# A change to a kernel

A Trainium2 kernel in raw Bass. Each change is traced through the code before it is run; then its result is given, and at the end why.

## The inputs

From the reference program:

~~~python
D_MODEL = 1024
BATCH = 1
SEQ = 256
DEPTH = 2
HEAD_DIM = 64
BRANCH_WIDTH = D_MODEL
N_BRANCH = 3
SSM_INNER = BRANCH_WIDTH
SSM_HEAD_DIM = 64
SSM_HEADS = SSM_INNER // SSM_HEAD_DIM
SSM_GROUPS = 4
SSM_HEADS_PER_GROUP = SSM_HEADS // SSM_GROUPS
SSM_STATE = 128
SSM_CONV_DIM = SSM_INNER + 2 * SSM_GROUPS * SSM_STATE
CONV_WIDTH = 4
SSD_CHUNK = 128
SWA_HEADS = BRANCH_WIDTH // HEAD_DIM
SWA_KV_HEADS = 4
SWA_GROUP = SWA_HEADS // SWA_KV_HEADS
SWA_WINDOW = 128
SWA_BLOCK = 128
FOX_HEADS = BRANCH_WIDTH // HEAD_DIM
FOX_BLOCK = 128
ROPE_THETA = 10000.0
NORM_EPS = 1e-6
IN_SIZES = (SSM_CONV_DIM, SSM_INNER, SSM_HEADS,
            SWA_HEADS * HEAD_DIM, SWA_KV_HEADS * HEAD_DIM, SWA_KV_HEADS * HEAD_DIM, BRANCH_WIDTH,
            FOX_HEADS * HEAD_DIM, FOX_HEADS * HEAD_DIM, FOX_HEADS * HEAD_DIM, FOX_HEADS, BRANCH_WIDTH,
            N_BRANCH * D_MODEL)
N_IN = sum(IN_SIZES)
CTX_LEN = 256
GRID_W = 64
N_Q_HEADS = 8
N_KV_HEADS = 2
WINDOW = 128
N_MOD = 6
def setup_inputs(seed=0):
    out = dict(first_inputs(seed))
    for name, value in second_inputs(seed + 1).items():
        if name != "x":
            out[name + "_2"] = value
    return out
def setup_inputs(seed=0):
    import zlib
    import numpy as np
    out = dict(_drawn_inputs(seed))
    spreads = {}
    factors = {'conv_b': 5.548,
     'sinks': 8.0,
     'ctx_2': 3.284,
     'norm_mix_2': 8.0,
     'norm_ffn_2': 6.566,
     'attn_sink_2': 8.0,
     'pool_scale_2': 8.0}
    for name, (base, spread) in spreads.items():
        noise = np.random.default_rng([zlib.crc32(name.encode()), seed]).standard_normal(out[name].shape)
        drawn = base * np.exp(spread * noise) if base else spread * noise
        out[name] = __import__('jax').numpy.asarray(drawn.astype(out[name].dtype))
    for name, factor in factors.items():
        out[name] = (out[name] * factor).astype(out[name].dtype)
    return out
~~~

## The kernel

This version passes the check below. Parts that the changes do not touch are left out, as marked.

~~~python
from contextlib import ExitStack
import numpy as np
import concourse.bass as bass
from concourse import mybir
F = mybir.dt.float32
R = mybir.dt.float32r
ACT = mybir.ActivationFunctionType
ALU = mybir.AluOpType
AX = mybir.AxisListType
NR = 3
NS = 3
CH = 2048
L = 2
# ... lines 14 to 24 left out
SWA_PERM = head_cols(swa_heads())
LAT_PERM = head_cols([0, 4, 1, 5, 2, 6, 3, 7])
O_XBC, O_ZA, O_DT, O_QB, O_KB, O_VB, O_ZB, O_QC, O_KC, O_VC, O_F, O_ZC, O_G = (
    int(v) for v in np.cumsum([0, 2048, 1024, 16, 1024, 256, 256, 1024, 1024, 1024, 1024, 16, 1024]))
VEC = {}
# ... lines 30 to 34 left out
CONST = {}
# ... lines 36 to 42 left out
class Core:
# ... lines 44 to 59 left out
    def inc(self, eng, fn, sem, by):
        self.n[sem] = self.n.get(sem, 0) + by
        self.q[eng].append(("op", fn, sem, by))
        return (sem, self.n[sem])
    def op(self, eng, fn, *toks, link=True):
        self.wait(eng, toks)
        if link and self.n.get(eng, 0):
            self.wait(eng, [(eng, self.n[eng])])
        return self.inc(eng, fn, eng, 1)
# ... lines 69 to 84 left out
def tt(out, a, b, op):
    return lambda e: e.tensor_tensor(out, a, b, op)
def stt(out, a, s, b, o0, o1):
    return lambda e: e.scalar_tensor_tensor(out=out, in0=a, scalar=s, in1=b, op0=o0, op1=o1)
def ts(out, a, s1, s2, o0, o1=None):
    if o1 is None:
        return lambda e: e.tensor_scalar(out, a, s1, None, o0)
    return lambda e: e.tensor_scalar(out, a, s1, s2, o0, o1)
def act(out, a, f, **k):
    return lambda e: e.activation(out, a, f, **k)
# ... lines 95 to 125 left out
class Weights:
    def __init__(self, K, plan, aps):
        self.K, self.plan, self.aps = K, plan, aps
# ... lines 129 to 135 left out
    def advance(self, i):
        K, a = self.K, self.aps
        n = len(self.plan)
        going = True
        while going:
# ... lines 141 to 150 left out
            if self.split < self.dmad and self.split <= i + NS - 1:
# ... lines 152 to 158 left out
                elif self.sowner[self.sidx % NS] is None:
# ... lines 160 to 165 left out
                    lo = K.op("g" if kind == "mod" else "v", tt(a["lo"][s][:, 0:w], a["raw"][r][:, 0:w], a["hi"][s][:, 0:w].bitcast(F),
# ... lines 167 to 175 left out
    def get(self, kind, w, fn):
# ... lines 177 to 181 left out
        t, s, _ = self.ready[i]
        return i, s, (t if isinstance(t, list) else [t])
    def done(self, i, tok):
        if self.plan is None:
            return
        _, s, sp = self.ready[i]
        if sp is None:
            self.rawfree[i % NR] = [tok]
            self.rawowner[i % NR] = None
        else:
            self.sfree[sp] = [tok]
            self.sowner[sp] = None
        self.advance(i + 1)
def wcols(name, idx, cols, rows=None):
    def fn(inp):
        m = inp[name][idx]
        m = m[rows] if rows is not None else m
        m = m[:, cols]
        return m.reshape(-1, 128, m.shape[1]).transpose(1, 0, 2).reshape(128, -1)
    return fn
def small_cols(l):
    def fn(inp):
        m = inp["w_in"][l]
# ... lines 205 to 208 left out
    return fn
def program(K, W, T):
    gr, sr = Ring(T["gb"]), Ring(T["sb"])
    V, C1, C2 = T["V"], T["C1"], T["C2"]
    X, RB, A, B = T["X"], T["RB"], T["A"], T["B"]
# ... lines 214 to 216 left out
    def c1(n, a=0, b=None):
        o, w = CONST[n]
        return C1[:, o + a:o + (w if b is None else b)]
    def c2(n, a=0, b=None):
        o, w = CONST2[n]
        return C2[:, o + a:o + (w if b is None else b)]
# ... lines 223 to 226 left out
    turn = [0, 0]
    def mod_turn():
        turn[0] += 1
        if turn[1] and turn[0] % turn[1] == 0:
            some_mods(1)
    def tick():
        for g in list(side):
            try:
                next(g)
            except StopIteration:
                side.remove(g)
    def drain():
        while side:
            tick()
    def later(f):
        def g():
            yield
            f()
        side.append(g())
    def staggered(makers, starts):
        t, live, makers = 0, [], list(zip(starts, makers))
        while live or makers:
# ... lines 249 to 253 left out
                except StopIteration:
                    live.remove(g)
            t += 1
# ... lines 257 to 267 stand in the diff
            b = gr.get()
            ms = list(range(m0, min(nm, m0 + per)))
            mms = []
            for j, m in enumerate(ms):
                o = b.t[:, j * tw:(j + 1) * tw]
                for k in range(nkt):
                    if callable(wt) and m == 0:
                        if mms:
                            K.run(mms, rd, b.free)
                            mms = []
                        K.wait("p", [wt(k)])
                    h_, l_ = hi[:, k, m * 128:(m + 1) * 128], lo[:, k, m * 128:(m + 1) * 128]
# ... lines 280 to 293 stand in the diff
            o = b.t[:, j * nc:(j + 1) * nc]
            for k in range(nkt):
                if callable(wt) and j == 0:
# ... lines 297 to 299 left out
                    K.wait("p", [wt(k)])
                h_, l_ = hi[:, k, c0:c0 + nc], lo[:, k, c0:c0 + nc]
                xh_, xl_ = xh(k)[:, tb * 128:(tb + 1) * 128], xl(k)[:, tb * 128:(tb + 1) * 128]
                mms += [MM(o, xh_, h_, k == 0, False), MM(o, xl_, h_, False, False),
                        MM(o, xh_, l_, False, k == nkt - 1)]
        return K.mm(mms, rd, None if callable(wt) else wt, b.free)
    def split_act(t, hi, lo, *w):
        h = K.op("a", act(hi, t, ACT.Copy), *w)
        return [h, K.op("v", tt(lo, t, hi.bitcast(F), ALU.subtract), h, *w)]
# ... lines 309 to 312 left out
    state = dict(sqw=None, sqt={})
# ... lines 314 to 316 left out
    t_cond = K.op("a", act(C4[:, :, 0, :], cond, ACT.Copy))
    t_cond = K.op("v", tt(C4[:, :, 1, :], cond, C4[:, :, 0, :].bitcast(F), ALU.subtract), t_cond)
    t_mod = []
    def mod_chunk(l, c):
        i, s, rd = chunk("mod", CH, wcols("w_mod_2", l, np.arange(c * 256, c * 256 + 256)))
        parts = [T[q][s][:, :].rearrange("p (k c) -> p k c", k=8) for q in ("hi", "lo")]
        b = gr.get()
        t = K.mm([MM(b.t[0:4, 0:256], C4[:, k, :, :].rearrange("p q c -> p (q c)"), q[:, k, :],
                     k == 0 and q is parts[0], k == 7 and q is parts[1]) for k in range(8) for q in parts],
                 rd, t_cond, b.free)
        W.done(i, t)
        e = K.op("a", act(T["MT"][:, :], b.t[0:4, 0:256], ACT.Copy), t, state.get("mtr"), link=False)
        release(b, e)
        def turned():
            yield
            b = gr.get()
            t = K.mm([TR(b.t[:, 4 * m:4 * m + 4], T["MT"][:, m * 128:(m + 1) * 128], ident[0:4, 0:4]) for m in range(2)],
                     e, b.free)
            state["mtr"] = t
            o = MOD[:, l * 96 + 4 * c:l * 96 + 4 * c + 4].rearrange("p (m c) -> p m c", m=2)
            ps = b.t[:, 0:8].rearrange("p (m q c) -> p m q c", m=2, q=2)
            K.op("v", tt(o, ps[:, :, 1, :], bc(vec("b_mod", l * 48 + 2 * c, 2), 2), ALU.add), t, link=False)
            v = K.op("v", tt(o, o, ps[:, :, 0, :], ALU.add))
            release(b, v)
            t_mod[:] = [v]
        side.append(turned())
    mods = [(l, c) for l in range(L) for c in range(24)]
    def some_mods(n):
        for _ in range(n):
            if mods:
                mod_chunk(*mods.pop(0))
    def squares(xs, tw, wt, c0=0):
        acc = T["SQA"][:, c0:c0 + tw]
        t = None
        for k in range(8):
            o = acc if k == 0 else T["SQ"][:, (k % 2) * 512:(k % 2) * 512 + tw]
            a_ = K.op("a", act(o, xs(k), ACT.Square), wt(k), state["sqw"] if k == 0 else None,
                      state["sqt"].get(k - 2), [("v", K.n["v"])] if k in (1, 2) and K.n.get("v") else None)
            if k:
                t = K.op("v", tt(acc, acc, o, ALU.add), a_, t)
                state["sqt"][k] = t
            if k % 2:
                yield
        state["sqt"] = {}
        state["sq"] = t
    def rstd(tw):
# ... lines 363 to 366 left out
        e = K.op("a", act(rs, b.t[:, 0:tw], ACT.Sqrt, scale=1.0 / 1024, bias=vec("small", 4)), tk,
# ... lines 368 to 370 left out
    def norm(xs, scale, shift, H, Lo, tw, war):
        rs, r = rstd(tw)
        out = []
        if shift is None:
            nt = [T["NT"][:, c * 512:c * 512 + 512].rearrange("p (k t) -> p k t", k=2) for c in range(2)]
            his = []
            for c in range(5):
                if c < 4:
                    o = nt[c % 2]
                    for k in range(2):
                        t = K.op("v", stt(o[:, k, :], xs(2 * c + k), scale(2 * c + k, 0), rs, ALU.mult, ALU.mult), r,
                                 out[2 * c - 4] if c > 1 else None, link=False)
                    his.append(K.op("a", act(H(2 * c, 2), o, ACT.Copy), t, war, link=False))
                if c:
                    h = his[c - 1]
                    v = K.op("v", tt(Lo(2 * c - 2, 2), nt[(c - 1) % 2], H(2 * c - 2, 2).bitcast(F), ALU.subtract), h, war,
                             link=False)
                    out += [[h, v]] * 2
# ... lines 389 to 410 stand in the diff
    def Aa(o, n):
        return A[:, o:o + n]
    XC = Aa(0, 4096).rearrange("p (m t) -> p m t", m=16)
# ... lines 414 to 417 left out
    QC = Ba(0, 2048).rearrange("p (m t) -> p m t", m=8)
    KC = Ba(2048, 2048).rearrange("p (m t) -> p m t", m=8)
    VC = Ba(4096, 2048).rearrange("p (b c) -> p b c", b=2)
    MG = QC
    HH = RB[:, 0:2048].rearrange("p (k t) -> p k t", k=8)
    HL = RB[:, 2048:4096].rearrange("p (k t) -> p k t", k=8)
    YH = RB[:, 4096:6144].rearrange("p (k t) -> p k t", k=8)
    YL = RB[:, 6144:8192].rearrange("p (k t) -> p k t", k=8)
    hh, hl = (lambda k: HH[:, k, :]), (lambda k: HL[:, k, :])
    yh, yl = (lambda k: YH[:, k, :]), (lambda k: YL[:, k, :])
    hh2, hl2 = (lambda k, n: HH[:, k:k + n, :]), (lambda k, n: HL[:, k:k + n, :])
# ... lines 429 to 434 left out
    def evac_copy(dst, eng="a", war=()):
        def f(ms, b, tok):
            o = dst(ms)
            n = len(ms)
            src = b[:, 0:n * 256].rearrange("p (m t) -> p m t", m=n)
            if eng == "a":
                return [K.op("a", act(o, src, ACT.Copy), tok, *war)]
            return [K.op("v", cp(o, src), tok, *war)]
        return f
    def attn_group(g, Qt, Kt, Vt, t0, t1, prep, add0, add1, sinks, out, w, PT, key):
        wt = None
        if prep:
            wt = prep()
            yield
            yield
# ... lines 450 to 452 left out
        for z, b in ((0, b1), (1, b2)):
            r = slice(64 * z, 64 * z + 64)
# ... lines 455 to 459 left out
        mx, nm, sm, ri, es = (base[:, 8 * i:8 * i + 8] for i in range(5))
        ps0 = b0.t[:, :].rearrange("p (h c) -> p h c", h=4)
        e0 = K.op("v", stt(t0, ps0, 0.125, add0, ALU.mult, ALU.add), p0, wt, st)
        release(b0, e0)
        for b, i in ((b1, 0), (b2, 1)):
            ps = b.t[:, :].rearrange("p (h c) -> p h c", h=2)
            e1 = K.op("v", stt(t1[:, 2 * i:2 * i + 2, :], ps, 0.125, add1[:, 2 * i:2 * i + 2, :], ALU.mult, ALU.add),
# ... lines 467 to 470 left out
        if sinks is not None:
# ... lines 472 to 518 left out
    def small(l, wt):
        i, s, rd = chunk("split", 1024, small_cols(l))
        hi = T["hi"][s][:, 0:1024].rearrange("p (k c) -> p k c", k=8)
        lo = T["lo"][s][:, 0:1024].rearrange("p (k c) -> p k c", k=8)
# ... lines 523 to 527 left out
        tok = K.mm(mms, rd, wt, b.free)
# ... lines 529 to 531 left out
        bias = V[0:64, VEC["small"][0] + l:VEC["small"][0] + l + 1]
# ... lines 533 to 573 left out
    def fox(l, w):
        BC = Aa(4096, 1024).rearrange("p (h t) -> p h t", h=4)
        PT = Ba(6144, 1536).rearrange("p (h c) -> p h c", h=4)
        def group(g):
# ... lines 578 to 580 left out
            def prep():
# ... lines 582 to 586 left out
                a_ = K.op("g", tt(t0, bc(cq[0], 128), BC[:, :, 0:128], ALU.subtract), bt, col, pr, state["xcfree"])
# ... lines 588 to 599 left out
    def swa(l, w):
# ... lines 601 to 603 left out
        def group(g):
# ... lines 605 to 611 left out
            def vt(kb, hd):
                o_ = (2 * (g // 2) + hd % 2) * 64
# ... lines 614 to 617 left out
    def ssm(l, w):
# ... lines 619 to 621 left out
        for _ in range(2):
# ... lines 623 to 628 left out
        def group(g):
# ... lines 630 to 633 left out
            wt = [w, state["foxdone"], pr]
# ... lines 635 to 644 left out
            e1 = K.op("a", act(CB, cb.t[:, 0:256].rearrange("p (c t) -> p c t", c=2), ACT.Copy), t, wt, link=False)
            e2 = K.op("a", act(BT, cb.t[:, 256:384], ACT.Copy), t, link=False)
# ... lines 647 to 652 left out
            for c in range(2):
                e3 = K.op("v", tt(XD[:, c], xt4[:, c], bc(dtc[c], 64), ALU.mult), t2, wt, col, link=False)
            release(xt, e3)
            yield
            ds = SM[:, 32 + 4 * (g % 2):36 + 4 * (g % 2)]
            K.op("v", tt(ds, AB[:, :, 127], acc[0], ALU.subtract), bt)
            f1 = K.op("v", ts(ds, ds, 0.0, None, ALU.min))
            CE = regs["ce"].rearrange("p (h t) -> p h t", h=4)
            x1_ = K.op("a", act(CE, AB[:, :, 128:256], ACT.Exp), bt, wt, link=False)
            f2 = K.op("a", act(ds, ds, ACT.Exp), f1)
            for c in range(2):
                K.op("v", tt(AB[:, :, c * 128:(c + 1) * 128], AB[:, :, c * 128:(c + 1) * 128], bc(acc[c], 128),
                             ALU.subtract), x1_, link=False)
            m1_ = K.op("v", ts(AB, AB, 0.0, None, ALU.min))
            m2_ = K.op("a", act(AB, AB, ACT.Exp), m1_)
            yield
# ... lines 669 to 674 left out
            yield
            sb = sr.get()
            t3 = K.mm([MM(sb.t[:, 0:256], BT, regs["xs"], True, True)], e2, f3, sb.free)
            s1 = K.op("a", act(regs["st"], sb.t[:, 0:256], ACT.Copy), t3, wt)
            release(sb, s1)
            yield
            yb = sr.get()
            mms = []
            for hd in range(4):
                r = slice(64 * (hd % 2), 64 * (hd % 2) + 64)
# ... lines 685 to 689 left out
            for m in range(2):
                y = K.op("v", stt(XC[:, 2 * g + m, :], XC[:, 2 * g + m, :], vec("dskip", l * 8 + 2 * g + m),
                                  yb.t[:, m * 256:(m + 1) * 256], ALU.mult, ALU.add), py)
# ... lines 693 to 697 left out
    def zgate(l, off, perm, Y, ytok, dst):
        for c in range(4):
            cols = off + (perm[c * 256:c * 256 + 256] if perm is not None else np.arange(c * 256, c * 256 + 256))
            def evac(ms, b, tok, c=c):
                z = T["Z"][:, (c % 2) * 512:(c % 2) * 512 + 512].rearrange("p (m t) -> p m t", m=2)
                t = K.op("a", act(z, b[:, :].rearrange("p (m t) -> p m t", m=2), ACT.Silu), tok, state.get(("z", c % 2)))
                y = Y[:, 2 * c:2 * c + 2, :]
                v = K.op("v", tt(y, y, z, ALU.mult), t, ytok())
                state[("z", c % 2)] = v
# ... lines 707 to 713 stand in the diff
            def eg(ms, b, tok):
                t = None
                for m in range(2):
                    t = K.op("a", act(G[:, m, :], b[:, m * 256:(m + 1) * 256], ACT.Sigmoid,
                                      bias=vec("gate_b", (l * 3 + i) * 8 + 2 * c + m)), tok, state.get(("G", c % 2)),
# ... lines 719 to 725 stand in the diff
            def ep(ms, b, tok):
                ps = b[:, :].rearrange("p (m t) -> p m t", m=2)
                mg = MG[:, 2 * c:2 * c + 2, :]
                if first:
                    v = K.op("v", tt(mg, ps, G, ALU.mult), tok, toks[c], ytoks(), link=False)
                    r = v
                else:
                    r = K.op("v", tt(G, ps, G, ALU.mult), tok, toks[c], link=False)
                    v = K.op("v", tt(mg, mg, G, ALU.add), r)
# ... lines 735 to 741 stand in the diff
        gate(1)
        for c in range(4):
# ... lines 744 to 749 stand in the diff
        raw_ = flat.rearrange("p (m t) -> p m t", t=256)
        t = K.op("a", act(raw_, ps, ACT.Copy), tok, state.get("t1a"), state.get("t1b"), state.get(("rope", p)), link=False)
        def rest():
            b = sr.get()
            pm = K.mm([MM(b.t[:, :], c1(cosn), flat, True, True)], t, b.free)
            cs, sn = (cap(i).unsqueeze(1).to_broadcast([128, 2, 256]) for i in range(2))
            v = K.op("v", tt(dst, b.t[:, :].rearrange("p (m t) -> p m t", t=256), sn, ALU.mult), pm, war)
            release(b, v)
            K.op("v", tt(raw_, raw_, cs, ALU.mult), link=False)
            v = K.op("v", tt(dst, dst, raw_, ALU.add))
# ... lines 760 to 762 left out
    def layer1(l):
        ht = norm(x1, lambda k, z: vec("norm_w", l * 8 + k), None, hh2, hl2, 256, state.get("hfree"))
        h = state["h"] = ht
        fr = [state.get("arena")]
        def vproj(off, n, dst, hw):
            v = None
            for c in range(n):
                i, s, rd = chunk("split", CH, wcols("w_in", l, off + np.arange(c * 256, c * 256 + 256)))
                hi = T["hi"][s][:, :].rearrange("p (k c) -> p k c", k=8)
                lo = T["lo"][s][:, :].rearrange("p (k c) -> p k c", k=8)
                b = gr.get()
                t = gemm_tok(hi, lo, 8, 0, 256, hh, hl, (0, 1), b, hw, rd)
                W.done(i, t)
                o = dst[:, :, c * 256:c * 256 + 256]
                v = K.op("a", act(o, b.t[:, :].rearrange("p (b c) -> p b c", b=2), ACT.Copy), t, fr)
                release(b, v)
                mod_turn()
                tick()
            return v
        def first(k):
            return ht[k]
        qk = {}
        def qkc(g, hw):
            for off, D in ((O_QC, QC), (O_KC, KC)):
                def ev(ms, b, tok, D=D):
                    t = K.op("a", act(D[:, 2 * g:2 * g + 2, :], b[:, :].rearrange("p (m t) -> p m t", m=2), ACT.Copy), tok, fr,
# ... lines 789 to 791 left out
                gemm(wcols("w_in", l, off + np.arange(g * 256, g * 256 + 256)), 8, 256, hh, hl, 256, ev, hw)
        qkc(0, first)
# ... lines 794 to 802 left out
        def evac_conv(c):
            def f(ms, b, tok):
                o = XC[:, 2 * c:2 * c + 2, :]
                vv = None
                for m in range(2):
                    t = 2 * c + m
                    a_ = K.op("a", act(o[:, m, :], b[:, m * 256:(m + 1) * 256], ACT.Identity,
                                       scale=vec("conv_w", (l * 4 + 3) * 16 + t), bias=vec("conv_b", l * 16 + t)), tok,
                              state.get("xcw"), link=False)
                for j in (1, 2, 3):
                    for m in range(2):
                        t = 2 * c + m
                        vv = K.op("v", stt(o[:, m, j:256], b[:, m * 256:(m + 1) * 256 - j], vec("conv_w", (l * 4 + 3 - j) * 16 + t),
                                           o[:, m, j:256], ALU.mult, ALU.add), a_)
# ... lines 817 to 821 left out
        for c in (4, 6, 5, 7, 0, 1, 2, 3):
            gemm(wcols("w_in", l, O_XBC + np.arange(c * 256, c * 256 + 256)), 8, 256, hh, hl, 256, evac_conv(c), h)
# ... lines 824 to 827 left out
        def dst_split(c, v):
            later(lambda: yt.append(split_act(QC[:, 2 * c:2 * c + 2, :], YH[:, 2 * c:2 * c + 2, :],
                                              YL[:, 2 * c:2 * c + 2, :], v, state.get("yfree"))))
        zgate(l, O_ZC, None, QC, lambda: state["foxdone"], dst_split)
        fr = [state["foxdone"]]
        for c in range(4):
            def er(ms, b, tok, c=c):
                return (rope_pair(QB[:, 2 * c:2 * c + 2, :], b[:, :].rearrange("p (m t) -> p m t", t=256), tok,
                                      "swap1", lambda i: c1("rope1", 256 * i, 256 * i + 256), 256, fr))
            gemm(wcols("w_in", l, O_QB + SWA_PERM[c * 256:c * 256 + 256]), 8, 256, hh, hl, 256, er, h)
        def er(ms, b, tok):
            return (rope_pair(KBt[:, :, :], b[:, :].rearrange("p (m t) -> p m t", t=256), tok,
                                  "swap1", lambda i: c1("rope1", 256 * i, 256 * i + 256), 256, fr))
        gemm(wcols("w_in", l, O_KB + np.arange(256)), 8, 256, hh, hl, 256, er, h)
# ... lines 842 to 848 left out
        def grouped():
            for c in range(4):
# ... lines 851 to 854 left out
                t = K.op("a", act(T1[:, c * 256:c * 256 + 256], b.t[:, 0:256], ACT.Copy), t, state.get("rope"), link=False)
                release(b, t)
                if c % 2:
                    rs = T1[:, (c // 2) * 512:(c // 2) * 512 + 512]
                    e = K.op("a", act(rs, rs, ACT.Sqrt, scale=1.0 / 256, bias=vec("small", 4)), t)
# ... lines 860 to 865 left out
                yield
# ... lines 867 to 874 left out
        gated_proj(l, 2, None, True, lambda: yt)
        for c in range(4):
            toks.append(split_act(XC[:, 2 * c:2 * c + 2, :], YH[:, 2 * c:2 * c + 2, :], YL[:, 2 * c:2 * c + 2, :],
                                  ya["n"], state["yfree"]))
        gated_proj(l, 0, None, False, lambda: toks)
        drain()
        state["xcw"] = toks
        state["swadone"] = [state["yo"], state["pv"]]
        yt_b = []
        def dst_b(c, v):
# ... lines 885 to 897 stand in the diff
            def eo(ms, b, tok, c=c):
                xs = X[:, 2 * c:2 * c + 2, 0, :]
# ... lines 900 to 909 stand in the diff
        rs, r = rstd(256)
        return [K.op("v", stt(x1(k), x1(k), scale(k), rs, ALU.mult, ALU.mult), r, link=False) for k in range(8)]
    side.append(squares(x1, 256, lambda k: t_x))
# ... lines 913 to 915 left out
    W.start()
    turn[1] = 5
    t_2 = []
# ... lines 919 to 925 stand in the diff
    K.wait("a", [t_2[0]])
    K.wait("v", t_2)
    K.wait("p", t_2)
    state["x"] = plain_norm(lambda k: vec("fnorm", k))
    H2 = RB[:, 0:4096].rearrange("p (k t) -> p k t", k=8)
    HL2 = RB[:, 4096:8192].rearrange("p (k t) -> p k t", k=8)
    Y2 = RB[:, 8192:12288].rearrange("p (k t) -> p k t", k=8)
    YL2 = RB[:, 12288:16384].rearrange("p (k t) -> p k t", k=8)
# ... lines 934 to 937 left out
    M2 = Aa(3072, 4096).rearrange("p (k t) -> p k t", k=8)
    G2 = Aa(7168, 1024).rearrange("p (k t) -> p k t", k=2)
    E = T["E"]
    low = CONST["swap1"][0]
    SS = [E[:, 0:512], E[:, 512:1024], E[:, 1024:1536], C1[:, low:low + 512], C1[:, low + 512:low + 1024],
# ... lines 943 to 950 left out
    def s1(l, j, nm):
        src = MOD[:, l * 96 + 16 * j:l * 96 + 16 * j + 16].rearrange("p (k z) -> p k z", k=8)
        o = S1S[:, 0:16].rearrange("p (k z) -> p k z", k=8)
        K.op("v", ts(o, src, 1.0, None, ALU.add), t_mod)
        return K.op("v", tt(o, o, bc(vec(nm, l * 8, 8), 2), ALU.mult))
# ... lines 956 to 958 left out
    def block2(l):
        last = l == L - 1
        TW = 512
        tw = 256 if last else 512
        nz = tw // 256
        h2 = lambda n: (lambda k: H2[:, k, 0:n])
        l2 = lambda n: (lambda k: HL2[:, k, 0:n])
        y2 = lambda n: (lambda k: Y2[:, k, 0:n])
        yl2 = lambda n: (lambda k: YL2[:, k, 0:n])
# ... lines 968 to 971 left out
        h = norm(lambda k: x2(k, TW), lambda k, z: S1S[:, 2 * k + z:2 * k + z + 1], lambda k, z: modv(l, 0, k, z),
                 h2(TW), l2(TW), TW, s2["free"])
        fr = s2["free"]
        uft = [c3[0]]
        for c in range(2):
            i, s, rd = chunk("split", CH, wcols("w_in_2", l, 768 + np.arange(c * 256, c * 256 + 256)))
            hi = T["hi"][s][:, :].rearrange("p (k c) -> p k c", k=8)
            lo = T["lo"][s][:, :].rearrange("p (k c) -> p k c", k=8)
            for z in range(nz):
                b = gr.get()
                tok = gemm_tok(hi, lo, 8, 0, 256, h2(512), l2(512), (2 * z, 2 * z + 1), b,
                               (lambda k: h[k]) if c == 0 and z == 0 else h, rd)
                if z == nz - 1:
                    W.done(i, tok)
                v = K.op("a", act(UF[:, 2 * z:2 * z + 2, c * 256:c * 256 + 256],
                                  b.t[:, :].rearrange("p (b c) -> p b c", b=2), ACT.Copy), tok, fr)
                release(b, v)
                uft.append(v)
        yfree = fr
# ... lines 991 to 993 left out
        def second(q, lhs, width, Yh, Yl, scale=1.0):
# ... lines 995 to 1003 left out
        def mixes():
# ... lines 1005 to 1023 left out
            def four_second(j, z, q):
# ... lines 1025 to 1027 left out
                zz = slice(z * 256, z * 256 + 256)
# ... lines 1029 to 1040 left out
        hi = T["hi"][s][:, :].rearrange("p (k c) -> p k c", k=8)
        lo = T["lo"][s][:, :].rearrange("p (k c) -> p k c", k=8)
# ... lines 1043 to 1048 left out
        tok = K.mm(mms, rd, h, b.free)
        def rope2(dst, ps, tok, both):
# ... lines 1051 to 1055 left out
            done = [t]
# ... lines 1057 to 1074 left out
        tok = gemm_tok(hi, lo, 8, 128, 128, h2(512), l2(512), (0, 1, 2, 3), b, h, rd)
# ... lines 1076 to 1092 left out
        def pair(z, m, qb, n):
# ... lines 1094 to 1096 left out
            mx, nm, sm, es, ri = (base[:, 2 * i:2 * i + 2] for i in range(5))
# ... lines 1098 to 1101 left out
            for gg in range(2):
                r = slice(64 * gg, 64 * gg + 64)
# ... lines 1104 to 1107 left out
                if z == 0:
                    e = K.op("v", stt(S, b.t[:, 0:nk], 0.125, c2("mask2", qb * 512, qb * 512 + 512), ALU.mult, ALU.add),
                             t, pr, ufree, state[("rope", 0)], state[("rope", 1)], link=False)
                else:
                    e = K.op("v", ts(S, b.t[:, 0:nk], 0.125, None, ALU.mult), t, pr, ufree, link=False)
# ... lines 1113 to 1117 left out
            mm_ = K.op("v", ts(nm, mx, -1.0, None, ALU.mult))
            yield
            for gg in range(2):
                K.op("a", act(es[:, gg:gg + 1], sk[gg], ACT.Exp, bias=nm[:, gg:gg + 1]), mm_, link=False)
                S = sl[gg][:, 0:nk]
                x = K.op("a", act(S, S, ACT.Exp, bias=nm[:, gg:gg + 1], accum_out=sm[:, gg:gg + 1]), mm_, link=False)
            yield
            K.op("v", tt(sm, sm, es, ALU.add), x, link=False)
            K.op("v", rcp(ri, sm))
            nb = nk // 128
            for gg in range(2):
                S = sl[gg][:, 0:nk]
                v = K.op("v", ts(S, S, ri[:, gg:gg + 1], None, ALU.mult), link=gg == 0)
# ... lines 1131 to 1133 left out
                if gg == 0:
                    e = K.op("a", act(S, c.t[:, 0:nk], ACT.Copy), tr, link=False)
# ... lines 1136 to 1139 left out
            yield
            d = sr.get()
            tok = None
            for gg in range(2):
                r = slice(64 * gg, 64 * gg + 64)
# ... lines 1145 to 1149 left out
            t = K.op("a", act(o, d.t[:, 0:128], ACT.Copy), tok, state.get(("ntr2", n % 2)), ufree, link=False)
            release(d, t)
            oo = slice(z * 256 + qb * 128, z * 256 + qb * 128 + 128)
            sa = split_act(o, Y2[:, m, oo], YL2[:, m, oo], t, yfree)
            state[("ntr2", n % 2)] = sa
            at.append(sa)
# ... lines 1156 to 1162 stand in the diff
                def eg(ms, b, tok):
                    for j, m in enumerate(ms):
                        s2["gt", m] = K.op("a", act(G2[:, m, 0:tw], b[:, j * tw:(j + 1) * tw], ACT.Sigmoid), tok,
                                           s2.get(("g2", m)), ufree, link=False)
                    return [s2["gt", ms[-1]]]
                def ep(ms, b, tok, c=c, bi=bi):
                    r = None
                    for j, m in enumerate(ms):
                        mg = M2[:, 2 * c + m, 0:tw]
                        g = G2[:, m, 0:tw]
                        ps = b[:, j * tw:(j + 1) * tw]
                        if bi == 1:
                            r = v = K.op("v", tt(mg, ps, g, ALU.mult), tok, s2["gt", m], ufree, link=False)
                        else:
                            r = K.op("v", tt(g, ps, g, ALU.mult), tok, s2["gt", m], link=False)
                            v = K.op("v", tt(mg, mg, g, ALU.add))
# ... lines 1179 to 1192 stand in the diff
            for z in range(nz):
                xs = X[:, k, z, :]
                r.append(K.op("v", stt(xs, ps[:, z * 256:z * 256 + 256], modv(l, j, k, z), xs, ALU.mult, ALU.add), tok))
# ... lines 1196 to 1201 stand in the diff
                r = []
# ... lines 1203 to 1210 stand in the diff
        s1(l, 4, "nffn")
        h = norm(lambda k: x2(k, tw), lambda k, z: S1S[:, 2 * k + z:2 * k + z + 1], lambda k, z: modv(l, 3, k, z),
                 h2(tw), l2(tw), tw, [olast, mt])
        VT = Aa(0, 2048).rearrange("p (s m t) -> p s m t", s=2, m=2)
        GT = Aa(2048, 2048).rearrange("p (s m t) -> p s m t", s=2, m=2)
        af = {}
        dn = {}
        dlast = [None]
        def down(g):
            nt = min(4, 22 - 4 * g)
            yv = (g % 2) * 4
            for half in range(2):
                def ed(ms, b, tok, half=half):
                    r = []
# ... lines 1225 to 1233 stand in the diff
            g = pr // 2
            p2 = pr % 2
            fin = {}
            for vg in range(2):
                dstt = (VT, GT)[vg]
                def ec(ms, b, tok, vg=vg, dstt=dstt):
# ... lines 1240 to 1245 left out
                    for j, m in enumerate(ms):
                        ps, o, cw = parts(j, m)
                        a_ = K.op("a", act(o, ps, ACT.Copy, scale=cw(1)), tok, s2.get(("f", vg, p2)), mt)
                    for j, m in enumerate(ms):
                        ps, o, cw = parts(j, m)
                        K.op("v", stt(o[:, :, 1:256], ps[:, :, 0:255], cw(0), o[:, :, 1:256], ALU.mult, ALU.add), a_)
                        v = K.op("v", stt(o[:, :, 0:255], ps[:, :, 1:256], cw(2), o[:, :, 0:255], ALU.mult, ALU.add))
                        out.append(v)
                    if vg == 1:
                        def rest(vs=tuple(out), g=g, p2=p2):
                            for j, m in enumerate(ms):
# ... lines 1257 to 1260 left out
                                sa = split_act(v_, Y2[:, yi, 0:tw], YL2[:, yi, 0:tw], v2, dn.get(g - 2), olast)
                                af.setdefault(g, []).append(sa)
# ... lines 1263 to 1266 left out
                gemm(wcols("w_up_2", l, vg * DFF + np.arange(pr * 256, pr * 256 + 256)), 8, 256, h2(tw), l2(tw), tw, ec,
                     (lambda k: h[k]) if pr == 0 and vg == 0 else h)
            if p2 == 1 and g >= 1:
                down(g - 1)
        drain()
        down(4)
# ... lines 1273 to 1278 stand in the diff
    for l in range(L):
        block2(l)
    out = plain_norm(lambda k: vec("nfin", k))
    o = K.dma("s", T["out"], X[:, :, 0, :], "o", out)
    K.wait("s", [o, state["cu"][1]])
def make_plan():
# ... lines 1285 to 1296 left out
    T = {k: Fake() for k in ("V", "C1", "C2", "X", "RB", "A", "B", "SM", "raw", "hi", "lo", "dV", "dC1", "dC2", "dC3", "dX",
                             "MOD", "SQ", "SQA", "RS", "NT", "T1", "ST", "CU", "SP", "COL", "CF", "INI", "dCU", "Z", "S1S", "C4", "MT", "E", "out")}
    T["gb"], T["sb"] = [Bank(Fake()) for _ in range(4)], [Bank(Fake()) for _ in range(4)]
    W = Weights(None, None, None)
    program(Core(), W, T)
    return W.specs
def build(nc, plan, d):
    with ExitStack() as ctx:
        def sb(name, shape, dt=F):
# ... lines 1306 to 1308 left out
        T["hi"] = [sb(f"hi{i}", [128, CH], R) for i in range(NS)]
        T["lo"] = [sb(f"lo{i}", [128, CH], R) for i in range(NS)]
# ... lines 1311 to 1314 left out
        T["B"] = nc.alloc_sbuf_tensor_at("t_B", [128, 8192], F, offset=base + 32768)
# ... lines 1316 to 1334 left out
        ps = [ctx.enter_context(nc.psum_tensor(f"ps{i}", [128, 512], F)) for i in range(8)]
        T["gb"] = [Bank(p) for p in ps[0:4]]
        T["sb"] = [Bank(p) for p in ps[4:8]]
        T["dCU"] = [nc.dram_tensor(f"cu_scratch{l}", (64, 256), F, kind="Internal").ap() for l in range(L)]
        T["dV"], T["dC1"], T["dC2"], T["dC3"], T["dX"], T["out"] = d["V"], d["C1"], d["C2"], d["C3"], d["X"], d["out"]
        K = Core()
        W = Weights(K, plan, {"raw": T["raw"], "hi": T["hi"], "lo": T["lo"], "W": d["W"]})
# ... lines 1342 to 1353 left out
        def _(e):
            play(e, "s")
        @blk.tensor
        def _(e):
            play(e, "p")
        @blk.vector
        def _(e):
            play(e, "v")
        @blk.scalar
        def _(e):
            play(e, "a")
        @blk.gpsimd
        def _(e):
            play(e, "g")
def constants():
# ... lines 1369 to 1396 left out
    axis, half, fr = dd // 32, (dd // 16) % 2, dd % 16
# ... lines 1398 to 1401 left out
    ms = []
# ... lines 1403 to 1409 left out
    for g, w in enumerate((2, 4, 8, 16)):
        lo, hi = np.clip(t - w // 2, 0, 256), np.clip(t - w // 2 + w, 0, 256)
# ... lines 1412 to 1427 left out
def kernel(**inputs):
# ... lines 1429 to 1435 left out
    for i, (k, w, fn) in enumerate(specs):
        Wd[i, :, 0:w] = fn(inp)
    V = np.zeros((128, NV), f)
# ... lines 1439 to 1484 left out
~~~

## The check

Each version is built for the chip and then run in the instruction-level simulator with its race detector on. The run must end, and the outputs must be finite and agree with the reference within bounds. A version can fail by a data race, a semaphore race, a deadlock, NaN or inf, wrong values, a read of memory that it has not written, or a refusal by the build. The simulator fills memory that was never written with NaN and refuses most reads of bytes that still belong to an earlier tile. The race detector takes semaphore waits and drains, with what follows from them, as order. Queue order serves between TensorE's matmuls and transposes, except in the row-tile case below; on another engine it does not order a compute instruction's write after an earlier compute instruction's read, whatever the distance. It also counts as data races, when nothing orders them, two engines on one PSUM bank and 32-partition quadrant, reads included; two matmuls from different row tiles of one tiling mode into one bank and quadrant; and two Pool instructions in which different Q7 cores both read or both write the same 16 partitions, the cores being counted from each operand's start partition. A wait on an engine's compute instruction covers its earlier compute instructions. Most reads of SBUF or PSUM bytes last written under another tensor's name are refused, padding included.

## Change 1, to the kernel above

~~~diff
--- before.py
+++ after.py
@@ -257,11 +257,11 @@
             yield
     def chunk(kind, w, fn):
         return W.get(kind, w, fn)
-    def gemm(fn, nkt, ncol, xh, xl, tw, evac, wt, tiles=None):
+    def gemm(fn, nkt, ncol, xh, xl, tw, evac, wt, urgent=False):
         i, s, rd = chunk("split", nkt * ncol, fn)
         hi = T["hi"][s][:, 0:nkt * ncol].rearrange("p (k c) -> p k c", k=nkt)
         lo = T["lo"][s][:, 0:nkt * ncol].rearrange("p (k c) -> p k c", k=nkt)
-        nm = ncol // 128 if tiles is None else tiles
+        nm = ncol // 128
         per = 512 // tw
         tok = None
         for m0 in range(0, nm, per):
@@ -280,14 +280,18 @@
                     mms += [MM(o, h_, xh(k), k == 0, False), MM(o, h_, xl(k), False, False),
                             MM(o, l_, xh(k), False, k == nkt - 1)]
             tok = K.mm(mms, rd, None if callable(wt) else wt, b.free)
-            if ms[-1] == nm - 1 and nm == ncol // 128:
+            if ms[-1] == nm - 1 and not urgent:
                 W.done(i, tok)
             release(b, *evac(ms, b.t, tok))
+            if ms[-1] == nm - 1 and urgent:
+                tick()
+                W.done(i, tok)
             if state.get("fine") and ms[-1] < nm - 1:
                 tick()
-        mod_turn()
-        tick()
-        return i, hi, lo, tok
+        if not urgent:
+            mod_turn()
+            tick()
+        return tok
     def gemm_tok(hi, lo, nkt, c0, nc, xh, xl, tbs, b, wt, rd):
         mms = []
         for j, tb in enumerate(tbs):
@@ -389,22 +393,18 @@
             return out
         sl = state["slots"]
         lag = []
-        def finish(k, o, t):
-            a_ = None
-            for z in range(tw // 256):
-                zz = slice(z * 256, z * 256 + 256)
-                a_ = K.op("a", act(o[:, zz], o[:, zz], ACT.Identity, scale=scale(k, z), bias=shift(k, z)), t, link=False)
-            return K.op("a", act(H(k), o, ACT.Copy), a_, war)
+        def low(k, o, h):
+            return [h, K.op("g" if k % 2 else "v", tt(Lo(k), o, H(k).bitcast(F), ALU.subtract), h, war, link=False)]
         for k in range(8):
             o = sl[k % 4][:, 0:tw]
             t = K.op("v", tt(o, xs(k), rs, ALU.mult), r, out[k - 4] if k > 3 else None, state.get("slotw"), link=False)
-            h = finish(k, o, t)
-            lag.append((k, o, h))
+            m = K.op("a", act(o[:, 0:256], o[:, 0:256], ACT.Identity, scale=scale(k, 0), bias=shift(k, 0)), t, link=False)
+            if tw == 512:
+                t = K.op("v", ts(o[:, 256:512], o[:, 256:512], scale(k, 1), shift(k, 1), ALU.mult, ALU.add))
+            lag.append((k, o, K.op("a", act(H(k), o, ACT.Copy), m, t, war, link=False)))
             if k:
-                k_, o_, h_ = lag[k - 1]
-                out.append([h_, K.op("v", tt(Lo(k_), o_, H(k_).bitcast(F), ALU.subtract), h_, war, link=False)])
-        k_, o_, h_ = lag[7]
-        out.append([h_, K.op("v", tt(Lo(k_), o_, H(k_).bitcast(F), ALU.subtract), h_, war, link=False)])
+                out.append(low(*lag[k - 1]))
+        out.append(low(*lag[7]))
         return out
     def Ba(o, n):
         return B[:, o:o + n]
@@ -707,7 +707,7 @@
                 dst(c, v)
                 return [t]
             gemm(wcols("w_in", l, cols), 8, 256, hh, hl, 256, evac, state["h"])
-    def gated_proj(l, i, perm, first, ytoks):
+    def gated_proj(l, i, perm, first, ytoks, then=None):
         toks = {}
         def gate(c):
             G = Gs[:, c % 2, :, :]
@@ -719,7 +719,7 @@
                              state["foxdone"], link=False)
                 toks[c] = t
                 return [t]
-            gemm(wcols("w_in", l, O_G + i * 1024 + np.arange(c * 256, c * 256 + 256)), 8, 256, hh, hl, 256, eg,
+            state["glast"] = gemm(wcols("w_in", l, O_G + i * 1024 + np.arange(c * 256, c * 256 + 256)), 8, 256, hh, hl, 256, eg,
                  state["h"])
         def proj(c):
             G = Gs[:, c % 2, :, :]
@@ -735,7 +735,7 @@
                 state[("G", c % 2)] = v
                 state[("mg", c)] = v
                 return [r]
-            _, _, _, t = gemm(wcols("w_proj", (l, i), np.arange(c * 256, c * 256 + 256), perm), 8, 256, yh, yl, 256,
+            t = gemm(wcols("w_proj", (l, i), np.arange(c * 256, c * 256 + 256), perm), 8, 256, yh, yl, 256,
                               ep, ytoks())
             state["yfree"] = t
         gate(0)
@@ -744,6 +744,11 @@
             proj(c)
             if c < 2:
                 gate(c + 2)
+            if then and c == 1:
+                then(0)
+                then(1)
+            if then and c == 2:
+                then(2)
     def rope_pair(dst, ps, tok, cosn, cap, tw, war):
         p = state["rp"] = 1 - state.get("rp", 0)
         flat = T1[:, p * 512:p * 512 + 512]
@@ -885,13 +890,13 @@
             later(lambda: yt_b.append(split_act(QB[:, 2 * c:2 * c + 2, :], YH[:, 2 * c:2 * c + 2, :],
                                                 YL[:, 2 * c:2 * c + 2, :], v, state["yfree"])))
         zgate(l, O_ZB, SWA_PERM, QB, lambda: state["swadone"], dst_b)
-        gated_proj(l, 1, SWA_PERM, False, lambda: yt_b)
+        mt = []
+        def msplit(c):
+            mt.append(split_act(MG[:, 2 * c:2 * c + 2, :], HH[:, 2 * c:2 * c + 2, :], HL[:, 2 * c:2 * c + 2, :],
+                                state[("mg", c)], state["glast"]))
+        gated_proj(l, 1, SWA_PERM, False, lambda: yt_b, msplit)
         state["swadone"] = [state["swadone"], yt_b]
-        state["hfree"] = state["yfree"]
-        mt = []
-        for c in range(4):
-            mt.append(split_act(MG[:, 2 * c:2 * c + 2, :], YH[:, 2 * c:2 * c + 2, :], YL[:, 2 * c:2 * c + 2, :],
-                                state[("mg", c)], state["yfree"]))
+        msplit(3)
         xt = [None] * 8
         side.append(squares(x1, 256, lambda k: xt[k]))
         for c in range(4):
@@ -900,10 +905,10 @@
                 v = K.op("v", tt(xs, b[:, :].rearrange("p (m t) -> p m t", m=2), xs, ALU.add), tok)
                 xt[2 * c] = xt[2 * c + 1] = v
                 return [v]
-            _, _, _, last = gemm(wcols("w_out", l, np.arange(c * 256, c * 256 + 256)), 8, 256, yh, yl, 256, eo,
-                                 (lambda k: mt[k // 2]) if c == 0 else mt)
+            last = gemm(wcols("w_out", l, np.arange(c * 256, c * 256 + 256)), 8, 256, hh, hl, 256, eo,
+                        (lambda k: mt[k // 2]) if c == 0 else mt, urgent=c == 3)
         drain()
-        state["yfree"] = last
+        state["hfree"] = last
         state["arena"] = [mt, state["swadone"], last]
         state["x"] = xt
     def plain_norm(scale):
@@ -919,7 +924,7 @@
     layer1(0)
     t_2[:] = [K.dma("s", X[:, :, 1, :], T["dX"][:, :, 1, :], "x2"), K.dma("s", C2[:, :], T["dC2"], "c2")]
     layer1(1)
-    turn[1] = 1
+    turn[1] = 0
     while len(mods) > 24:
         some_mods(1)
         drain()
@@ -1156,7 +1161,10 @@
         units = [(z, m, qb) for z in range(nz) for m in range(4) for qb in range(2)]
         side.append(staggered([lambda u=u, n=n: pair(*u, n) for n, u in enumerate(units)], range(len(units))))
         mtok = {}
-        glast = None
+        mt = []
+        def msplit(ks):
+            for k in ks:
+                mt.append(split_act(M2[:, k, 0:tw], H2[:, k, 0:tw], HL2[:, k, 0:tw], mtok[k], glast))
         for bi, k0, nkt, wn, perm, yw in ((1, 4, 2, "w_br_pool_2", None, yt), (2, 6, 2, "w_br_four_2", None, yt),
                                           (0, 0, 4, "w_br_attn_2", LAT_PERM, at)):
             for c in range(4):
@@ -1179,14 +1187,16 @@
                         mtok[2 * c + m] = v
                         s2["g2", m] = v
                     return [r]
-                _, _, _, glast = gemm(wcols("w_in_2", l, 1280 + bi * 1024 + np.arange(c * 256, c * 256 + 256)), 8, 256,
+                glast = gemm(wcols("w_in_2", l, 1280 + bi * 1024 + np.arange(c * 256, c * 256 + 256)), 8, 256,
                                       h2(tw), l2(tw), tw, eg, h)
                 if bi == 0 and c == 0:
                     drain()
+                if bi == 0 and c == 3:
+                    msplit(range(6))
                 gemm(wcols(wn, l, np.arange(c * 256, c * 256 + 256), perm), nkt, 256,
                      lambda k: Y2[:, k0 + k, 0:tw], lambda k: YL2[:, k0 + k, 0:tw], tw, ep, yw)
         state["fine"] = False
-        mt = [split_act(M2[:, k, 0:tw], H2[:, k, 0:tw], HL2[:, k, 0:tw], mtok[k], glast) for k in range(8)]
+        msplit((6, 7))
         xt = [[] for _ in range(8)]
         def xadd(j, k, ps, tok):
             r = []
@@ -1196,6 +1206,7 @@
             xt[k] = r
             return r
         olast = None
+        turn[1] = 0 if last else 1
         side.append(squares(lambda k: x2(k, tw), tw, lambda k: xt[k]))
         for c in range(4):
             def eo(ms, b, tok, c=c):
@@ -1203,8 +1214,8 @@
                 for j, m in enumerate(ms):
                     r += xadd(2, 2 * c + m, b[:, j * tw:(j + 1) * tw], tok)
                 return r
-            _, _, _, olast = gemm(wcols("w_out_2", l, np.arange(c * 256, c * 256 + 256)), 8, 256, h2(tw), l2(tw), tw, eo,
-                                    (lambda k: mt[k]) if c == 0 else mt)
+            olast = gemm(wcols("w_out_2", l, np.arange(c * 256, c * 256 + 256)), 8, 256, h2(tw), l2(tw), tw, eo,
+                         (lambda k: mt[k]) if c == 0 else mt, urgent=c == 3)
         drain()
         if not last:
             c3[0] = K.dma("s", Aa(5120, 3072), T["dC3"], "c3", mt)
@@ -1225,9 +1236,9 @@
                     for j, m in enumerate(ms):
                         r += xadd(5, half * 4 + m, b[:, j * tw:(j + 1) * tw], tok)
                     return r
-                _, _, _, t = gemm(wcols("w_down_2", l, np.arange(half * 512, half * 512 + 512),
+                t = gemm(wcols("w_down_2", l, np.arange(half * 512, half * 512 + 512),
                                         np.arange(g * 512, g * 512 + nt * 128)), nt, 512,
-                                  lambda k: Y2[:, yv + k, 0:tw], lambda k: YL2[:, yv + k, 0:tw], tw, ed, af[g])
+                                  lambda k: Y2[:, yv + k, 0:tw], lambda k: YL2[:, yv + k, 0:tw], tw, ed, af[g], urgent=g == 5 and half == 1)
                 dn[g] = t
                 dlast[0] = t
         for pr in range(11):
@@ -1273,6 +1284,7 @@
         side.append(squares(lambda k: x2(k, tw), tw, lambda k: xt[k]))
         down(5)
         drain()
+        turn[1] = 0
         state["x"] = xt
         s2["free"] = [dlast[0], s2[("f", 0, 0)], s2[("f", 0, 1)], xt]
     c3 = [K.dma("s", Aa(5120, 3072), T["dC3"], "c3", state["arena"])]
~~~

### Trace

1. Hunks in order.
- `gemm`: `tiles` becomes `urgent`. An urgent call ticks after the last evacuation, then calls `W.done`, and skips `mod_turn()` and the closing `tick()`. It returns `tok`.
- `norm`: the z=1 half of a 512-wide slot moves to VectorE `ts`; odd-k `Lo` subtractions move to GpSimd.
- `gated_proj`: adds `state["glast"]` and the callback `then`.
- `layer1`: merged splits go to `HH`/`HL` instead of `YH`/`YL`; `hfree` becomes `last`, and `yfree` keeps the last proj token.
- `turn[1]` is 0 after `layer1(1)`, 1 before `w_out_2` of a non-last block, and 0 at block end. This moves the remaining mod chunks, which touch `T["MT"]`, `MOD` and gb banks.
- `block2`: `msplit` is called early with `glast`; `w_out_2` c=3 and the last `w_down_2` gemm are urgent.

2. `norm`, slots. At k=0, v writes `o`, `m` on a waits for `t`, and `ts` on `o[:, 256:512]` uses the default link, so it waits for v's newest token, which is `t`. The Copy waits for `m`, for the rebound `t`, and for `war`. At k=4 slot 0 is rewritten after `out[0]`, appended at k=1. At k=7 it waits for `out[3]`, which holds the GpSimd token of k=3. The order holds.

3. Is the GpSimd operation legal? `tt(Lo(k), o, H(k).bitcast(F), ...)` has all operands in SBUF over 128 partitions. It waits for `h` and `war`, and consumers wait for `h[k]`, which includes the g token. Each core stays on its own partitions, so nothing is read across cores. With `tw` 256 the `ts` is skipped and the second half is never used.

4. Can `HH` be overwritten while gates still read it? The order is gate 0, gate 1, proj 0, gate 2, proj 1, gate 3, then(0), then(1). At that point `glast` is gate 3's token, the last reader of the normed values in `hh`. `state[("mg", 0)]` and `("mg", 1)` are set by then. then(2) follows proj 2, and `msplit(3)` follows proj 3. `mt` thus fills in order 0..3, as `mt[k // 2]` needs. `w_out` reads `hh, hl`, and `state["hfree"] = last` guards the next write.

5. `block2` `msplit(range(6))` runs at bi=0, c=3, after the last gate gemm. That call set `glast`, and no later gemm of the section reads `H2`. Chunks 0..2 have set `mtok[0..5]`; 6 and 7 follow the final proj. `msplit` sees `glast` through the closure at call time. This closes too.

6. Urgent tick and squares. In layer1, c=0 gives k=0,1 by its closing tick, and c=3 gives k=6,7 by its urgent tick, after `eo` has set `xt[6]` and `xt[7]`. For tw=512 the urgent tick comes only at `ms[-1] == nm - 1`, with both of that chunk's tiles evacuated. For `down(5)`, half 0 gives k=0,1 and half 1 gives k=2,3, and `drain()` gives the rest. No empty wait is read.

7. Are there enough mod turns? Block 0 offers three in `w_out_2` (c=0..2), 22 in the up gemms, and 11 in the downs, 36 in all. The loop `while len(mods) > 24` leaves at most 24, so they all fit before `s1` of block 1. In the printed code layer1's `turn[1] = 5` over roughly 128 turns takes about 25 of 48, so about 23 remain.

8. Does back-to-back `mod_turn` keep `MT` safe? `MT` is one buffer. `mod_chunk` writes it by `e = K.op("a", act(T["MT"][:, :], ...), t, state.get("mtr"), link=False)`. The reader is in `turned()`, which starts with `yield`; only its second `next` issues the transposes and sets `state["mtr"] = t`. Two ticks must therefore pass between one chunk's append and the next chunk's `mod_chunk`.

9. Counting ticks in `w_out_2` of block 0, with `turn[1]` = 1 and `state["fine"] = False` set just above:
- gemm c=0 ends with `mod_turn()`: chunk A writes `MT` (e_A), and turned A joins `side`. Then `tick()`: turned A reaches its `yield`.
- gemm c=1: tw=512, so `per` is 1 and `nm` is 2, but the inner `tick()` needs `fine` and does not run. `mod_turn()`: chunk B writes `MT` (e_B), waiting for B's matmuls and the old `mtr`, which is the transpose before A. A's transpose has not been issued.
- `tick()`: turned A now issues its transposes from `MT`, waiting for e_A and `b.free`.

10. Does something order TR_A and e_B? TR_A follows B's matmuls on TensorE, but e_B also only follows those matmuls. `b.free` is for the bank now taken from the ring of four; the gets before it are two for gemm c=1 and one for chunk B, so this one comes round to chunk A's bank or older, whose release is e_A or earlier. It is not e_B. The wait on e_A covers earlier ScalarE operations, not the later e_B. So a ScalarE write and a TensorE read of the same `MT` bytes are unordered. The Trainium skill says engines run independently and are ordered only by semaphores.

11. Why was this absent before? Most of the remaining chunks were then taken from the branch section's 24 gemms, ahead of `state["fine"] = False`. There a `fine` tick inside each 512-wide gemm would give the second `next` before the next `mod_turn()`. The line setting `fine` true is left out, but the `w_out_2` section is printed in full and the flag is false there.

12. The values also go wrong: TR_A is issued after e_B in program order and would usually read B's chunk or a mixture, and C's write then waits only for TR_A. The modulation of block 1 is shifted by a chunk.

13. Weighing. The `MT` conflict is present on every schedule, since the missing edge is in the emitted program; at least two chunks must remain, and about 23 do. A race should be reported before output values are compared. The other moves close. The forecast is a data race between the ScalarE write of `MT` for one mod chunk and the TensorE transpose of the previous one, in block 0's `w_out_2`.

Verdict before the run: it fails with a data race (chance of passing: 5 in 100).

### Result

The version failed with a data race.

~~~text
RaceCondition: Single-core race (core 0)
WRITE(t_MT) without proper synchronization with prior op READ(t_MT) which is PE instruction #9068, but this WRITE is only synchronized with PE instructions through #9067.
Prior Instruction I-10762 :  PE Matmult wait:S[s_a]>=908 out=[dt.float32@ps0_set:[[512, 128], [1, 4]]] in=[dt.float32@t_C1_set:[[1408, 4], [1, 4]], dt.float32@t_MT_set:[[256, 4], [1, 128]]] start_tensor_calc=True stop_tensor_calc=True is_transpose=True tile_size=(32, 128) tile_position=(0, 0) 
Current Instruction I-22667 : ACT Activation out=[dt.float32@t_MT_set:[[256, 4], [1, 256]]] in=[dt.float32@ps3_set:[[512, 4], [1, 256]], 0, 1, 0] func=ActivationFunctionType.Copy  update:S[s_a]++1
~~~

## Trying a fix

Steps 8 to 11 found this fault. PE #9068, I-10762, is chunk A's transpose, reading `t_MT` into `ps0`; I-22667 is chunk B's Copy from `ps3`. B's wait reaches only PE #9067, since `state["mtr"]` predates A. While both chunks use the one `MT` buffer, a repair must issue A's transposes before B's Copy collects its waits.

~~~diff
--- before.py
+++ after.py
@@ -323,4 +323,6 @@
     t_mod = []
     def mod_chunk(l, c):
+        for _ in state.get("turned", ()):
+            pass
         i, s, rd = chunk("mod", CH, wcols("w_mod_2", l, np.arange(c * 256, c * 256 + 256)))
         parts = [T[q][s][:, :].rearrange("p (k c) -> p k c", k=8) for q in ("hi", "lo")]
@@ -344,5 +346,6 @@
             release(b, v)
             t_mod[:] = [v]
-        side.append(turned())
+        state["turned"] = turned()
+        side.append(state["turned"])
     mods = [(l, c) for l in range(L) for c in range(24)]
     def some_mods(n):
~~~

Each `mod_chunk` first finishes the previous `turned()`, so `state["mtr"]` names the latest transposes when `MT` is rewritten. `tick()` removes an exhausted generator harmlessly. The flush takes a gb bank, but `gemm` has released its own before `mod_turn()`, and all waits name tokens already issued. The main risk is another fault that this race hid, in the early splits or the GpSimd subtractions of `norm`. A pass is more likely than not. Chance of passing: 80 in 100.

The patched version passed the check.

The pass confirms that finishing `turned()` first lets the copy wait for the previous transposes, and the race is gone; the patched version was not run on a chip. The patch cures the fault. A flush that finds work left gives up the transposes' later place, putting them ahead of the new chunk's matmuls. Tying the message to chunks A and B is likely rather than shown. No other writer of `MT` is printed.

## Why change 1 failed

The deciding rule, that engines are ordered only by semaphores, is the Trainium skill's, so a chip could be harmed as well. A wait on a recorded token therefore protects a buffer only if that token is its last reader's or one whose completion covers that reader.

Before the change most of the remaining chunks likely ran in the branch gemms, where `fine` added a second tick; the line that sets it is left out.

The trace in hindsight. Steps 8 to 10 decided it, and the bank count of step 10 agrees with the banks in the message.

Step 12 is not borne out where it says "would usually read B's chunk or a mixture", nor where it concludes that the modulation of block 1 "is shifted by a chunk". The two operations are on different queues, and in this run the message lists the transpose's READ as the prior operation and the copy's WRITE as the current one. No output of the failing version was compared, and the patched version, which orders the pair, passed the comparison of values.

Step 11 rested on the left-out line that sets `fine`, and said so; step 7's count of layer turns rested partly on left-out lines. The result settles that at least two chunks remained to collide.

To carry over. When deferred work is moved to another loop, count how many generator steps run between two uses of its single buffer, and check that the reader's token is recorded before the next write is emitted, or that another wait of that write covers the reader.
